# A change to a kernel

A Trainium2 kernel in raw Bass. Each change is traced through the code before it is run; then its result is given, and at the end why.

## The inputs

From the reference program:

~~~python
D_MODEL = 1024
BATCH = 1
SEQ = 1024
DEPTH = 1
GRID_W = 64
CTX_LEN = 256
HY_WIDTH = 512
HY_ORDER = 2
HY_COLS = (HY_ORDER + 1) * HY_WIDTH
S5_WIDTH = 512
S5_GROUP = 16
S5_GROUPS = S5_WIDTH // S5_GROUP
S5_STATE = 64
MIX_WIDTH = HY_WIDTH + S5_WIDTH
IN_COLS = HY_COLS + S5_WIDTH
SHORT_CONV = 3
POS_EMB_DIM = 33
FILTER_WIDTH = 64
FILTER_OUT = HY_ORDER * 2 * HY_WIDTH
DECAY_FAST = 0.3
DECAY_SLOW = 1.5
DECAY_TARGET = 1e-2
N_EXPERTS = 16
EXPERT_FF = 2816
CAPACITY_FACTOR = 2
N_MOD = 6
NORM_EPS = 1e-6
kernel_name = "hybrid_hyena_s5_ec_dit_block"
~~~

The reference program's inputs, by name, type and shape:

~~~text
x: float32 [1, 1024, 1024]
c: float32 [1, 1024]
ctx: float32 [1, 256, 1024]
c_ctx: float32 [1024]
mod_w: float32 [1, 1024, 6144]
mod_b: float32 [1, 6144]
norm1_g: float32 [1, 1024]
norm2_g: float32 [1, 1024]
w_in: float32 [1, 1024, 2048]
w_out: float32 [1, 1024, 1024]
conv_w: float32 [1, 3, 1536]
conv_b: float32 [1, 1536]
hy_w1: float32 [1, 33, 64]
hy_b1: float32 [1, 64]
hy_freq: float32 [1, 2, 64]
hy_w2: float32 [1, 64, 64]
hy_b2: float32 [1, 64]
hy_w3: float32 [1, 64, 2048]
hy_b3: float32 [1, 2048]
hy_bias: float32 [1, 2, 512]
s5_lam_re: float32 [1, 2, 32, 64]
s5_lam_im: float32 [1, 2, 32, 64]
s5_log_step: float32 [1, 2, 32]
s5_b_re: float32 [1, 2, 32, 64, 16]
s5_b_im: float32 [1, 2, 32, 64, 16]
s5_c_re: float32 [1, 2, 32, 16, 64]
s5_c_im: float32 [1, 2, 32, 16, 64]
s5_d: float32 [1, 512]
s5_glu_w: float32 [1, 512, 512]
s5_glu_b: float32 [1, 512]
router_w: float32 [1, 1024, 16]
ex_w_gate: float32 [1, 16, 1024, 2816]
ex_w_up: float32 [1, 16, 1024, 2816]
ex_w_down: float32 [1, 16, 2816, 1024]
final_g: float32 [1024]
~~~

## The kernel

This version passes the check below. Parts that the changes do not touch are left out, as marked.

~~~python
import math
from contextlib import ExitStack
import concourse.bass as bass
import numpy as np
from concourse import mybir
F32 = mybir.dt.float32
F32R = mybir.dt.float32r
I32 = mybir.dt.int32
U32 = mybir.dt.uint32
ALU = mybir.AluOpType
ACT = mybir.ActivationFunctionType
AX = mybir.AxisListType
P = 128
D = 1024
SEQ = 1024
CTX = 256
TOK = CTX + SEQ
KD = D // P
GRID = 64
HY = 512
HQ = HY // P
S5W = 512
NG, NP, NH = 32, 64, 16
PAIRS = NG // 2
T = 8
CH = TOK // T
CCH = CTX // T
XCH = SEQ // T
EPS = 1e-6
# ... lines 30 to 35 left out
NEXP = 2 * (T + 1)
LAGS = (2 * T - 1) * NH
ROWS = {"c": (0, 8), "c_ctx": (8, 8), "norm1": (16, 8), "conv": (24, 36), "conv_b": (60, 12),
        "d": (72, 4), "glu_b": (76, 4), "mod_b": (80, 16)}
NROWS = 96
def shape_constants():
# ... lines 42 to 55 left out
    inv = [fn(a).T / SEQ for a in (even, odd) for fn in (np.cos, np.sin)]
    out["dft_inverse"] = np.ascontiguousarray(np.stack([tiles(m) for m in inv])).astype(np.float32)
# ... lines 58 to 65 left out
    steps = np.concatenate([np.arange(T + 1), np.arange(T, -1, -1), np.arange(CH)])
# ... lines 67 to 69 left out
class Links:
    def __init__(self, eng, sem):
        self.eng, self.sem, self.n = eng, sem, 0
    def __call__(self, ins):
        self.n += 1
        ins.then_inc(self.sem, 1)
        self.eng.wait_ge(self.sem, self.n)
def bcast(ap, shape):
    return ap.unsqueeze(len(shape) - 1).to_broadcast(shape)
class Core:
    def __init__(self, nc, ctx, ins, consts, out):
        self.nc, self.ctx, self.i, self.c, self.out = nc, ctx, ins, consts, out
        self.base = -(-nc.sbuf_base // 32) * 32
        self.arena = ctx.enter_context(nc.sbuf_tensor("arena", [P, 206 * 256], F32))
        self.ps = ctx.enter_context(nc.psum_tensor("psum", [P, 8, 512], F32))
        a = self.arena
        kb = 256
        def at(first, n, start=0):
            return a[:, int((start + first) * kb):int((start + first) * kb) + int(n * kb)]
# ... lines 89 to 96 stand in the diff
        self.tmp = at(152, 24)
        self.bc = at(176, 20).rearrange("p (b n) -> p b n", b=5)
        small = at(196, 8)
        self.cols = small[:, 0:NROWS]
        self.mod_cols = small[:, 96:128].rearrange("p (j w) -> p j w", w=2)
        self.ident = small[:, 128:256]
        self.ones = small[:, 256:384]
        self.rstd = small[:, 384:400]
        self.inv_col = small[:, 400:404]
        self.scale1 = small[:, 404:420].rearrange("p (w k) -> p w k", w=2)
        self.gate_t = small[:, 420:436]
        self.idx_t = small[:, 436:452].bitcast(I32)
        self.idx_now = small[:, 452:453].bitcast(U32)
        self.inv_row = small[:, 512:1024]
        self.small = small
        self.extra = small[:, 1024:2048]
        s5p = at(204, 2)
        self.steps = s5p[:, 0:NEXP + CH]
# ... lines 115 to 120 left out
        self.mod_d = dram("scratch_mod", 4, D)
        self.z_u = nc.dram_tensor("scratch_u", (S5W, T, CH), F32).ap()
        self.z_y = nc.dram_tensor("scratch_y", (S5W, T, XCH), F32).ap()
        self.h2 = nc.dram_tensor("scratch_h2", (SEQ, D), F32).ap()
        self.moe = nc.dram_tensor("scratch_moe", (SEQ, D), F32).ap()
        self.stage_sems = []
    def over(self, name, first, n, dtype=F32R):
        return self.nc.alloc_sbuf_tensor_at(name, [P, n * 256], dtype, offset=self.base + first * 1024)[:, :]
    def sem(self, name):
        self.stage_sems.append(self.nc.alloc_semaphore(name=name))
        return self.stage_sems[-1]
# ... lines 132 to 136 left out
def prepare(k):
    nc, ps = k.nc, k.ps
    NC = 2 * PAIRS
    QA = 4
    NU, NSLOT = 24, 3
    tt, ts, stt = nc.vector.tensor_tensor, nc.vector.tensor_scalar, nc.vector.scalar_tensor_tensor
    sd = k.greg.rearrange("p (w j c) -> p w j c", w=2, j=8)
# ... lines 144 to 148 left out
    half = k.at(64, 4).rearrange("p (w c) -> p w c", w=2)
# ... lines 150 to 156 left out
    silu_c = k.at(136, 1).rearrange("p (k m) -> p k m", k=KD)
# ... lines 158 to 182 left out
    loaded, ready, turned, silu, colsd, hload, hmm, hready, sine, sload, rload, spread, sturned, bturned, brawd, ctd, bbd = (
        k.sem("a_" + n) for n in ("rows", "const", "turned", "silu", "cols", "hload", "hmm", "hready", "sine", "sload", "rload", "spread",
                                  "sturned", "bturned", "braw", "ct", "bbar"))
    used, ev, tr, rowput, kload, kmm, kf, absd, summed, asum, accd, amm, afree, sdr, own, pown, hybin = (
        k.sem("a_" + n) for n in ("used", "ev", "tr", "rowput", "kload", "kmm", "kf", "abs", "summed", "asum", "acc", "amm", "afree", "sd", "own", "pown", "hyb"))
    aready, adone, cn, otd, epd, bdd, str_, lmm, sev, put_in, put_out, put_lw = (
        k.sem("s_" + n) for n in ("aready", "adone", "cneg", "ot", "ep", "bd", "tr", "lmm", "ev", "put_in", "put_out", "put_lw"))
    dmm, cp, done = (k.sem("d_" + n) for n in ("mm", "cp", "done"))
    wgot = [k.sem(f"a_w{s}") for s in range(NSLOT)]
    biasin = [k.sem(f"a_bias{s}") for s in range(2)]
    dgot = [k.sem(f"d_got{s}") for s in range(2)]
    sput = [k.sem(f"d_put{s}") for s in range(2)]
    row_banks = (6, 0)
    def table(eng, link, out, q, d, cre, cim, first, sign, s0, s1):
        cols = slice(d * PAIRS + QA * q, d * PAIRS + QA * q + QA)
# ... lines 198 to 211 left out
    with nc.Block() as block:
        @block.sync
        def _(sp):
# ... lines 215 to 217 left out
            def unit(u):
# ... lines 219 to 221 left out
                sp.dma_start(wbuf[:, u % NSLOT], wmod[:, kk, c4 * 2 * D:(c4 + 1) * 2 * D]).then_inc(wgot[u % NSLOT], 16)
            def bias(c4):
                if c4 == 1:
                    sp.wait_ge(ready, 9)
                else:
                    sp.wait_ge(tr, 1)
# ... lines 228 to 230 left out
            def row_out(c4):
                sp.wait_ge(ev, c4 + 1)
# ... lines 233 to 242 left out
            def hyb(order):
                sp.wait_ge(absd, 8 * order + 7)
                sp.dma_start(fb[0:1, 0, 0, :], k.i["hy_bias"][0, order:order + 1, :]).then_inc(hybin, 16)
# ... lines 246 to 253 left out
            sp.dma_start(k.ident, k.c["identity"]).then_inc(loaded, 16)
# ... lines 255 to 556 left out
        def _(dve):
# ... lines 558 to 564 left out
            def kernel_rows(order, j):
# ... lines 566 to 576 left out
                tt(sd[:, 1, j, :], bw, fw, ALU.subtract).then_inc(kf, 1)
            def add_bias_tap(order):
                dve.wait_ge(amm, order + 1)
                dve.wait_ge(hybin, 16 * (order + 1))
                dve.wait_ge(kf, 8 * order + 8)
# ... lines 582 to 584 left out
                if order == 0:
                    nc.vector.reciprocal(k.inv_row, ps[:, 6, :]).then_inc(afree, 1)
                else:
                    nc.vector.reciprocal(k.inv_col, ps[:, 7, 0:HQ]).then_inc(afree, 1)
            def mod_row(c4):
# ... lines 590 to 592 left out
                tt(r, ps[:, 4, :], r, ALU.add).then_inc(ev, 1)
            def combine(g, pos):
# ... lines 595 to 600 left out
                if pair == 0:
                    tt(o[:, 2, :], b, h, ALU.subtract).then_inc(done, 1)
                else:
                    tt(o[:, 3, :], h, b, ALU.subtract).then_inc(done, 1)
# ... lines 605 to 610 left out
            def diagonals(q):
# ... lines 612 to 615 left out
                for w in range(2):
                    p = slice(NP * w, NP * w + NP)
                    for r in range(2):
                        src = bbar[p, r].rearrange("p (d a) h -> p d a h", d=2)[:, :, QA * q:QA * q + QA, :]
# ... lines 620 to 630 left out
            def steps1():
# ... lines 632 to 634 left out
                ts(w0, tau, float(T), None, ALU.mult).then_inc(aready, 1)
# ... lines 636 to 670 left out
            def modulation_columns():
                dve.wait_ge(tr, 1)
                r = ROWS["mod_b"][0]
                z = ps[:, 3, :].rearrange("p (b g r) -> p g b r", b=4, g=4)[:, :, :, 0:2]
                link(tt(k.mod_cols.rearrange("p (g b) w -> p g b w", g=4), z, bcast(k.cols[:, r:r + 16].rearrange("p (g b) -> p g b", g=4), [P, 4, 4, 2]), ALU.add))
                r = ROWS["norm1"][0]
                for w in range(2):
                    last = nc.vector.scalar_tensor_tensor(k.scale1[:, w, :], k.mod_cols[:, 8:16, w], 1.0, k.cols[:, r:r + 8], ALU.add, ALU.mult)
# ... lines 679 to 681 left out
            nc.vector.tensor_copy(k.cols, ps[:, 0, 0:NROWS]).then_inc(colsd, 1)
# ... lines 683 to 726 left out
            mod_row(2)
            states_table(2, 0)
            add_bias_tap(1)
            combine(4, 0)
            states_table(2, 1)
            combine(4, 1)
            diagonals(2)
            combine(5, 0)
            combine(5, 1)
            states_table(3, 0)
            combine(6, 0)
            states_table(3, 1)
            combine(6, 1)
            diagonals(3)
            combine(7, 0)
# ... lines 742 to 937 stand in the diff
    u = k.at(160, 16).rearrange("p (w c) -> p w c", w=8)
    mm, cp, own, done, inv, fin = k.sem(tag + "mm"), k.sem(tag + "cp"), k.sem(tag + "own"), k.sem(tag + "done"), k.sem(tag + "inv"), k.sem(tag + "fin")
    with nc.Block() as block:
        @block.sync
        def _(sp):
            for f in range(4):
                sp.dma_start(k.ring[:, f, :], k.c["dft_signal"][f].rearrange("p m k n -> p (m k n)")).then_inc(ring[f], 16)
                sp.dma_start(k.spec[:, :, f, :], k.spec_d[order, f].rearrange("p (a c) -> p a c", a=4)).then_inc(sgot[f], 16)
            for i in range(4):
                sp.wait_ge(mm, i + 1)
                sp.dma_start(k.ring[:, i, :], k.c["dft_inverse"][i].rearrange("p k n -> p (k n)")).then_inc(ring[i], 16)
        @block.tensor
        def _(pe):
            for f in range(4):
                pe.wait_ge(ring[f], 16)
# ... lines 953 to 958 left out
                last.then_inc(mm, 1)
            pe.wait_ge(done, 4)
            for n in range(8):
                par, tile = divmod(n, 4)
# ... lines 963 to 967 left out
                for cs in range(2):
                    m = k.ring[:, 2 * par + cs, :].rearrange("p (k n) -> p k n", k=4)
                    for kk in range(4):
                        a, b = m[:, kk, :], g[:, 2 * par + cs, kk, :]
                        a, b = (a[:, tile * P:(tile + 1) * P], b) if order == 0 else (b[:, tile * P:(tile + 1) * P], a)
                        last = nc.tensor.matmul(ps[:, n % 4, :], a, b, start=cs + kk == 0, stop=cs == 1 and kk == 3)
                last.then_inc(inv, 1)
        @block.scalar
        def _(act):
            for f in range(4):
                act.wait_ge(mm, f + 1)
                if f >= 2:
                    act.wait_ge(done, f - 1)
                nc.scalar.activation(half[:, f % 2, 0, :], ps[:, 4 * (f % 2) + 1, :], ACT.Copy)
                nc.scalar.activation(half[:, f % 2, 1, :], ps[:, 4 * (f % 2) + 3, :], ACT.Copy).then_inc(cp, 1)
        @block.vector
        def _(dve):
            link = Links(dve, own)
            tt = nc.vector.tensor_tensor
            for f in range(4):
# ... lines 988 to 990 left out
                co, so = half[:, f % 2, 0, :], half[:, f % 2, 1, :]
                re, um, reb, umb = (u[:, i, :] for i in range(4))
                tt(re, ps[:, b, :], co, ALU.add)
                tt(umb, ps[:, b, :], co, ALU.subtract)
                tt(um, ps[:, b + 2, :], so, ALU.add)
                link(tt(reb, ps[:, b + 2, :], so, ALU.subtract))
                for bar, (a, m) in enumerate(((re, um), (reb, umb))):
                    kre, kim = k.spec[:, 2 * bar, f, :], k.spec[:, 2 * bar + 1, f, :]
                    t0, t1, t2, t3 = (u[:, 4 + i, :] for i in range(4))
                    tt(t0, a, kre, ALU.mult)
# ... lines 1001 to 1003 left out
                    tt(a, t0, t1, ALU.add)
                    link(tt(m, t2, t3, ALU.subtract))
# ... lines 1006 to 1008 left out
                tt(g[:, 3, f, :], um, reb, ALU.subtract).then_inc(done, 1)
                dve.wait_ge(done, f + 1)
            for n in range(8):
                par, tile = divmod(n, 4)
                dve.wait_ge(inv, n + 1)
                if order == 0:
                    tt(k.v[:, n, :], ps[:, n % 4, :], k.x1[:, n, :], ALU.mult).then_inc(fin, 1)
# ... lines 1016 to 1018 left out
def s5(k):
    nc, ps = k.nc, k.ps
    NQ, A = 4, 4
# ... lines 1022 to 1029 left out
    smm, sev, angs, angc, sins, own, omm, oev, llgot, scand, std = (k.sem("q_" + n) for n in names)
    norm2 = k.at(164, 4)
    bgot = k.sem("q_rows")
    ugot, tgot, ogot, yput = ([k.sem(f"q_{n}{b}") for b in range(2)] for n in ("u", "in", "out", "put"))
    with nc.Block() as block:
        @block.sync
        def _(sp):
            src = k.z_u.rearrange("(g h) s j -> s h g j", h=NH)
            lsrc = k.s5_local.rearrange("a (w h) n -> w h a n", w=2)
            dst = k.z_y.rearrange("(g h) t j -> t h g j", h=NH)
            def load(q):
                b = q % 2
                sp.dma_start(et[b].rearrange("p r d a n -> p (r d a n)"), k.s5_in[q]).then_inc(tgot[b], 16)
                for s in range(T):
                    sp.dma_start(uc[b][NH * s:NH * s + NH, :, :], src[s, :, C * q:C * q + C, :]).then_inc(ugot[b], 16)
# ... lines 1045 to 1047 left out
            for w in range(2):
                for s in range(T):
                    sp.dma_start(ll[NH * s:NH * s + NH, :, w, :], lsrc[w, :, :, (T - 1 - s) * NH:(T - 1 - s) * NH + P]).then_inc(llgot, 16)
            for n, row in enumerate((k.G1, k.SH2, k.A2, k.G2)):
                sp.dma_start(k.bc[:, row, :], k.mod_d[n:n + 1, :].to_broadcast([P, D])).then_inc(bgot, 16)
            sp.dma_start(norm2, k.i["norm2_g"].to_broadcast([P, D])).then_inc(bgot, 16)
            sp.dma_start(k.bc[:, k.FG, :], k.i["final_g"].rearrange("(a n) -> a n", a=1).to_broadcast([P, D])).then_inc(bgot, 16)
# ... lines 1055 to 1061 left out
            for b in range(2):
                sp.wait_ge(yput[b], 16 * T * 2)
        @block.tensor
        def _(pe):
            def states(q):
                b = q % 2
                pe.wait_ge(tgot[b], 16 * (q // 2 + 1))
                pe.wait_ge(ugot[b], 16 * T * (q // 2 + 1))
# ... lines 1070 to 1085 left out
            def outputs(q):
                b = q % 2
                pe.wait_ge(ogot[b], 16 * (q // 2 + 1))
                if q == 0:
                    pe.wait_ge(llgot, 16 * 2 * T)
# ... lines 1091 to 1109 left out
        def _(act):
            def angles(q):
                cos, sin = arrays[q % 2][0:2]
                act.wait_ge(angs, q + 1)
                nc.scalar.activation(sin, sin, ACT.Sin, scale=TURN).then_inc(sins, 1)
# ... lines 1115 to 1137 left out
        def _(dve):
            link = Links(dve, own)
            tt, ts = nc.vector.tensor_tensor, nc.vector.tensor_scalar
            def angles(q):
# ... lines 1142 to 1145 left out
                for d in range(2):
                    cols = slice(d * PAIRS + A * q, d * PAIRS + A * q + A)
# ... lines 1148 to 1154 left out
            def factors(q):
                dec = arrays[q % 2][2]
                for d in range(2):
                    cols = slice(d * PAIRS + A * q, d * PAIRS + A * q + A)
# ... lines 1159 to 1186 left out
def glu_and_out(k):
    nc, ps = k.nc, k.ps
# ... lines 1189 to 1199 left out
    xhi, xlo, yhi, ylo, whi, wlo = (k.sem("g_" + n) for n in ("xhi", "xlo", "yhi", "ylo", "whi", "wlo"))
    loaded, pre, gel, mm, sig, fin, got, omm, own, xg, wgot, gwgot = (k.sem("g_" + n) for n in ("load", "pre", "gelu", "mm", "sig", "fin", "got", "omm", "own", "x", "w", "gw"))
    with nc.Block() as block:
        @block.sync
        def _(sp):
            sp.dma_start(yl, k.z_y.rearrange("(q p) t j -> p q (t j)", p=P)).then_inc(loaded, 16)
            for q in range(4):
                sp.dma_start(ul[:, q, :].rearrange("p (t j) -> p t j", t=T), k.z_u[q * P:(q + 1) * P, :, CCH:CH]).then_inc(loaded, 16)
            sp.dma_start(gw, k.i["s5_glu_w"].rearrange("l (q p) n -> p (l q) n", p=P)).then_inc(gwgot, 16)
            sp.dma_start(wo, k.i["w_out"].rearrange("l (q p) n -> p (l q) n", p=P)).then_inc(wgot, 16)
            sp.dma_start(x2, k.i["x"].rearrange("b (m p) n -> p (b m) n", p=P)).then_inc(xg, 16)
# ... lines 1211 to 1265 left out
        def _(pool):
            for kk in range(KD):
                pool.wait_ge(whi, kk + 1)
                nc.gpsimd.tensor_tensor(w_low[kk], wo[:, kk, :], w_high[kk].bitcast(F32), ALU.subtract).then_inc(wlo, 1)
# ... lines 1270 to 1300 left out
def route(k):
    nc, ps = k.nc, k.ps
# ... lines 1303 to 1305 left out
    sq = k.at(116, 4)
# ... lines 1307 to 1316 left out
    loaded, ss, mean, rt, hh, own, tr, tev, lmm, ex, atr, own3, ftr, exd = (k.sem("r_" + n) for n in ("load", "ss", "mean", "sqrt", "h2", "own", "tr", "tev", "lmm", "exp", "atr", "own3", "ftr", "exd"))
# ... lines 1318 to 1321 left out
        def _(sp):
            sp.dma_start(rw, k.i["router_w"].rearrange("l (k p) e -> p (l k) e", p=P)).then_inc(loaded, 16)
            for m in range(8):
                sp.wait_ge(hh, m + 1)
                sp.dma_start(k.h2[m * P:(m + 1) * P, :], h2[:, m % 3, :]).then_inc(put[m % 3], 16)
            sp.dma_start(k.moe.rearrange("(m p) n -> p m n", p=P), x2).then_inc(spilled, 16)
            for n in range(k.weights.NS):
                k.weights.load(sp, 0, n)
            for s in range(3):
                sp.wait_ge(put[s], 16 * len(range(s, 8, 3)))
            sp.wait_ge(spilled, 16)
        @block.scalar
        def _(act):
            for m in range(8):
                if m:
                    act.wait_ge(ss, m)
                nc.scalar.activation(sq, x2[:, m, :], ACT.Square, accum_out=k.rstd[:, m:m + 1]).then_inc(ss, 1)
            act.wait_ge(mean, 1)
            nc.scalar.activation(k.rstd[:, 0:8], k.rstd[:, 0:8], ACT.Sqrt).then_inc(rt, 1)
            for m in range(8):
                act.wait_ge(tr, m + 1)
                if m >= 2:
                    act.wait_ge(lmm, m - 1)
                nc.scalar.activation(h2t[:, m % 2, :], ps[:, 2 * (m % 2):2 * (m % 2) + 2, :].rearrange("p b n -> p (b n)"), ACT.Copy).then_inc(tev, 1)
            act.wait_ge(ex, 1)
            nc.scalar.activation(lg, lg, ACT.Exp).then_inc(exd, 1)
# ... lines 1348 to 1353 left out
        def _(pe):
            pe.wait_ge(loaded, 16)
            for m in range(8):
                pe.wait_ge(hh, m + 1)
                if m >= 2:
                    pe.wait_ge(tev, m - 1)
                for kk in range(KD):
                    last = nc.tensor.transpose(ps[:, 2 * (m % 2) + kk // 4, (kk % 4) * P:(kk % 4 + 1) * P], h2[:, m % 3, kk * P:(kk + 1) * P], k.ident)
                last.then_inc(tr, 1)
                if m:
                    logits(pe, m - 1)
            logits(pe, 7)
            pe.wait_ge(ex, 2)
            for m in range(4):
                last = nc.tensor.transpose(ps[0:NR, 5, m * P:(m + 1) * P], lg[:, 2 * m:2 * m + 2, :].rearrange("p h e -> p (h e)"), k.ident)
            last.then_inc(atr, 1)
            pe.wait_ge(ex, 3)
            for n, list_ in enumerate((vals, vrev, idf, irev)):
                last = nc.tensor.transpose(ps[:, 4, n * NR:(n + 1) * NR], list_, k.ident[0:NR, 0:NR])
            last.then_inc(ftr, 1)
# ... lines 1374 to 1420 left out
class Weights:
# ... lines 1422 to 1424 left out
    KH = KD // 2
    NS, NHI = 6, 3
# ... lines 1427 to 1429 left out
    def __init__(self, k):
        assert self.UNITS % self.NS == 0 and self.UNITS % self.NHI == 0
        self.raw = [k.over(f"w_raw{s}", 16 * s, 16, F32) for s in range(self.NS)]
        self.got = [k.ctx.enter_context(k.nc.semaphore(f"e_got{s}")) for s in range(self.NS)]
# ... lines 1434 to 1437 left out
    def load(self, eng, e, n):
        s, w = n % self.NS, self.elements(n)
        if n < self.DOWN:
            f0, cols = self.chunks[n // 4]
            k0 = self.KH * (n % 2)
            src = self.gate_up[n % 4 // 2][0, bass.ds(e, 1), :, k0:k0 + self.KH, f0:f0 + cols].rearrange("e p k f -> p (e k) f")
            dst = self.raw[s][:, 0:w].rearrange("p (k f) -> p k f", k=self.KH)
        else:
            d = n - self.DOWN
            src = self.down[d][0, bass.ds(e, 1)].rearrange("e p f n -> p (e f) n")
            dst = self.raw[s][:, 0:w].rearrange("p (f n) -> p f n", f=self.tiles[d])
        eng.dma_start(dst, src).then_inc(self.got[s], 16)
def experts(k):
    nc, ps = k.nc, k.ps
    wt = k.weights
    chunks, KH, NCW, FT, NS, NHI, UNITS, DOWN, tiles = wt.chunks, wt.KH, wt.NCW, wt.FT, wt.NS, wt.NHI, wt.UNITS, wt.DOWN, wt.tiles
    raw, got, elements = wt.raw, wt.got, wt.elements
# ... lines 1455 to 1477 left out
    def which(e):
        return bass.ds(e, 1)
    with nc.Block() as block:
        @block.sync
        def _(sp):
            def loads(e, first):
                for n in range(first, UNITS):
                    sp.wait_ge(used, multiplied(e, n - NS))
                    wt.load(sp, e, n)
            loads(0, NS)
            with sp.Fori(1, NE) as e:
                loads(e, 0)
        @block.gpsimd
        def _(pool):
            nc.gpsimd.memset(spare, 0.0).then_inc(spared, 1)
            nc.gpsimd.memset(zero, 0).then_inc(spared, 1)
            pool.wait_ge(spared, 2)
            nc.gpsimd.tensor_tensor(k.idx_now.bitcast(I32), k.idx_t[:, 0:1], zero, ALU.add).then_inc(idxr, 1)
            pool.wait_ge(idxr, 1)
            pool.indirect_dma_start(xe, None, k.h2, bass.IndirectOffsetOnAxis(ap=k.idx_now, axis=0)).then_inc(gat, 16)
            def tokens(e, last):
                if not last:
                    nc.gpsimd.tensor_tensor(idx_next.bitcast(I32), k.idx_t[:, bass.ds(e + 1, 1)], zero, ALU.add).then_inc(idxr, 1)
                    pool.wait_ge(idxr, 2 * e + 2)
                    pool.wait_ge(xtr, e + 1)
                    pool.wait_ge(spared, 2 * e + 2)
                    nc.gpsimd.tensor_tensor(spare, spare, spare, ALU.add).then_inc(spared, 1)
                    pool.indirect_dma_start(xe, None, k.h2, bass.IndirectOffsetOnAxis(ap=idx_next, axis=0)).then_inc(gat, 16)
                    pool.wait_ge(gat, e * 16 + 32)
                pool.wait_ge(yev, e + 2)
                if not last:
                    pool.wait_ge(spared, 2 * e + 3)
                    nc.gpsimd.tensor_tensor(spare, spare, spare, ALU.add).then_inc(spared, 1)
                pool.indirect_dma_start(k.moe, bass.IndirectOffsetOnAxis(ap=k.idx_now, axis=0), ye, None, compute_op=ALU.add).then_inc(put, 16)
                pool.wait_ge(put, e * 16 + 16)
                if not last:
                    nc.gpsimd.tensor_tensor(k.idx_now.bitcast(I32), idx_next.bitcast(I32), zero, ALU.add).then_inc(idxr, 1)
                    pool.wait_ge(idxr, 2 * e + 3)
            experts_of(pool, tokens)
        @block.tensor
        def _(pe):
# ... lines 1519 to 1523 left out
            def transpose_act(e, c):
# ... lines 1525 to 1527 left out
                for d in (2 * c, 2 * c + 1):
                    t = tiles[d]
                    cols = act_[:, 512 * (d % 2):512 * (d % 2) + P * t].rearrange("p (j i) -> p i j", i=t)
# ... lines 1531 to 1574 left out
        def _(act):
            def high_part(e, n):
                act.wait_ge(got[n % NS], e * (16 * UNITS // NS) + 16 * (n // NS + 1))
                act.wait_ge(used, multiplied(e, n - NHI))
                w = elements(n)
                nc.scalar.activation(high[n % NHI][:, 0:w], raw[n % NS][:, 0:w], ACT.Copy).then_inc(hi_done, 1)
# ... lines 1581 to 1606 left out
        def _(dve):
            def low_part(e, n):
                dve.wait_ge(hi_done, e * UNITS + n + 1)
                w = elements(n)
                nc.vector.tensor_tensor(low[n % NS][:, 0:w], raw[n % NS][:, 0:w], high[n % NHI][:, 0:w].bitcast(F32), ALU.subtract).then_inc(lo_done, 1)
# ... lines 1612 to 1640 left out
def finish(k):
# ... lines 1642 to 1644 left out
    sq = k.at(32, 4)
    ss, mean, rt, put, own = (k.sem("z_" + n) for n in ("ss", "mean", "sqrt", "put", "own"))
    outd, got = k.sem("z_out"), [k.sem(f"z_load{m}") for m in range(8)]
    with nc.Block() as block:
        @block.sync
        def _(sp):
            for m in range(8):
                sp.dma_start(x2[:, m, :], k.moe[m * P:(m + 1) * P, :]).then_inc(got[m], 16)
            for m in range(8):
                sp.wait_ge(put, m + 1)
                sp.dma_start(k.out[0, m * P:(m + 1) * P, :], o[:, m, :]).then_inc(outd, 16)
            sp.wait_ge(outd, 128)
        @block.scalar
        def _(act):
            for m in range(8):
                act.wait_ge(got[m], 16)
                if m:
                    act.wait_ge(rt, m)
                nc.scalar.activation(sq, x2[:, m, :], ACT.Square, accum_out=k.rstd[:, m:m + 1]).then_inc(ss, 1)
                act.wait_ge(mean, m + 1)
                nc.scalar.activation(k.rstd[:, m:m + 1], k.rstd[:, m:m + 1], ACT.Sqrt).then_inc(rt, 1)
        @block.vector
        def _(dve):
            link = Links(dve, own)
            for m in range(8):
                r = k.rstd[:, m:m + 1]
                dve.wait_ge(ss, m + 1)
                nc.vector.tensor_scalar(r, r, 1.0 / D, EPS, ALU.mult, ALU.add).then_inc(mean, 1)
                dve.wait_ge(rt, m + 1)
                link(nc.vector.reciprocal(r, r))
                dve.wait_ge(got[m], 16)
                nc.vector.scalar_tensor_tensor(o[:, m, :], x2[:, m, :], r, k.bc[:, k.FG, :], ALU.mult, ALU.mult).then_inc(put, 1)
# ... lines 1677 to 1680 left out
        k.weights = Weights(k)
# ... lines 1682 to 1707 left out
~~~

## The check

Each version is built for the chip and then run in the instruction-level simulator with its race detector on. The run must end, and the outputs must be finite and agree with the reference within bounds. A version can fail by a data race, a semaphore race, a deadlock, NaN or inf, wrong values, a read of memory that it has not written, or a refusal by the build. The simulator fills memory that was never written with NaN and refuses most reads of bytes that still belong to an earlier tile.

## Change 1, to the kernel above

~~~diff
--- before.py
+++ after.py
@@ -89,8 +89,8 @@
         self.at = at
         self.greg = at(0, 32)
         self.x2t = at(32, 16).rearrange("p (q t) -> p q t", q=HQ)
-        self.v = at(48, 16).rearrange("p (j c) -> p j c", j=8)
-        self.x1 = at(64, 16).rearrange("p (j c) -> p j c", j=8)
+        self.v = at(176, 16).rearrange("p (j c) -> p j c", j=8)
+        self.x1 = at(0, 16).rearrange("p (j c) -> p j c", j=8)
         self.h_high, self.h_low = (self.over(f"h_{n}", 48 + 40 * i, 40).rearrange("p (k t) -> p k t", k=KD) for i, n in enumerate(("high", "low")))
         self.spec = at(88, 32).rearrange("p (a f c) -> p a f c", a=4, f=4)
         self.ring = at(120, 32).rearrange("p (s n) -> p s n", s=4)
@@ -742,196 +742,272 @@
             combine(7, 1)
 def projection(k):
     nc, ps = k.nc, k.ps
-    NT = TOK // P
-    xin = k.at(0, 12).rearrange("p (s n) -> p s n", s=3)
-    xn = k.at(12, 8).rearrange("p (s n) -> p s n", s=2)
-    sq = k.at(20, 4)
-    got, ss, own_v, own_s, norm, tr, ev, tdone = k.sem("p_x"), k.sem("p_ss"), k.sem("p_dve"), k.sem("p_act"), k.sem("p_norm"), k.sem("p_tr"), k.sem("p_ev"), k.sem("p_sqrt")
-    h = k.over("p_h", 24, 8, F32).rearrange("p (s k t) -> p s k t", s=2, k=KD)
-    hhi, hlo, inv = k.sem("p_hhi"), k.sem("p_hlo"), k.sem("p_inv")
-    got3 = [k.sem(f"p_x{s}") for s in range(3)]
+    NT, NCT, NX = TOK // P, 16, 5
+    order = [(0, 0), (1, 0), (2, 0), (0, 1), (1, 1), (2, 1)] + [(c, s) for c in range(3, NCT) for s in range(3 if c >= 12 else 2)]
+    last_unit = {c: max(i for i, (x, _) in enumerate(order) if x == c) for c in range(NCT)}
+    spans = [(CTX, 512), (CTX + 512, 512), (0, CTX)]
+    tiles_of = [4, 8, NT]
+    late = {0: [4], 1: [5], 2: [6, 7], 4: [8], 6: [9]}
+    turns = {i: i - 11 for i in range(11, 27)}
+    xin = k.at(176, 4 * NX).rearrange("p (s n) -> p s n", s=NX)
+    xn = k.at(32, 8).rearrange("p (s n) -> p s n", s=2)
+    h = k.over("p_h", 40, 8, F32).rearrange("p (s k t) -> p s k t", s=2, k=KD)
+    sq = k.at(164, 4)
+    ubuf = k.at(164, 12)[:, 0:2 * TOK].rearrange("p (s n) -> p s n", s=2)
+    z_t = k.greg.rearrange("p (q t) -> p q t", q=2 * HQ)
+    got = [k.sem(f"p_x{s}") for s in range(NX)]
+    ss, mean, root, inv, norm, tr, ev, hhi, hlo = (k.sem("p_" + n) for n in ("ss", "mean", "root", "inv", "norm", "tr", "ev", "hhi", "hlo"))
+    mm, mid, conv, own, whi, wlo, vtr, vev = (k.sem("p_" + n) for n in ("mm", "mid", "conv", "own", "whi", "wlo", "vtr", "vev"))
+    uout = [k.sem(f"p_uout{s}") for s in range(2)]
     w_in = k.i["w_in"].rearrange("l (k p) n -> p (l k) n", p=P)
-    NW, NWH = 3, 3
+    NW = 3
     wraw = [k.over(f"p_wraw{s}", 128 + 8 * s, 8, F32).rearrange("p (k n) -> p k n", k=KD) for s in range(NW)]
     wlow = [k.over(f"p_wlow{s}", 128 + 8 * s, 8).rearrange("p (k n) -> p k n", k=KD) for s in range(NW)]
-    whigh = [k.over(f"p_whigh{s}", 152 + 4 * s, 4).rearrange("p (k n) -> p k n", k=KD) for s in range(NWH)]
-    whi, wlo = k.sem("p_whi"), k.sem("p_wlo")
+    whigh = [k.over(f"p_whigh{s}", 152 + 4 * s, 4).rearrange("p (k n) -> p k n", k=KD) for s in range(NW)]
     wgot = [k.sem(f"p_w{s}") for s in range(NW)]
-    def load_weights(sp, g):
-        sp.dma_start(wraw[g % NW], w_in[:, :, g * 256:(g + 1) * 256]).then_inc(wgot[g % NW], 16)
+    def half(slots, c):
+        return slots[(c // 2) % NW][:, :, (c % 2) * P:(c % 2 + 1) * P]
+    def out_of(c):
+        return z_t[:, c, :] if c < 8 else k.x2t[:, c - 8, :]
+    def rstd(ch):
+        return k.rstd[:, 2 * ch:2 * ch + 2]
     with nc.Block() as block:
         @block.sync
         def _(sp):
-            for n in range(NT):
-                if n >= 3:
-                    sp.wait_ge(norm, n - 2)
-                src = k.i["ctx"][0, n * P:(n + 1) * P, :] if n < 2 else k.i["x"][0, (n - 2) * P:(n - 1) * P, :]
-                sp.dma_start(xin[:, n % 3, :], src).then_inc(got3[n % 3], 16)
-            for g in range(NW):
-                load_weights(sp, g)
-        @block.scalar
-        def _(act):
-            def high_tile(n):
-                act.wait_ge(ev, n + 1)
-                nc.scalar.activation(k.h_high[:, :, n * P:(n + 1) * P], h[:, n % 2], ACT.Copy).then_inc(hhi, 1)
-            for n in range(NT):
-                act.wait_ge(got3[n % 3], 16 * (n // 3 + 1))
-                if n:
-                    act.wait_ge(ss, n)
-                nc.scalar.activation(sq, xin[:, n % 3, :], ACT.Square, accum_out=k.rstd[:, n:n + 1]).then_inc(ss, 1)
-                act.wait_ge(own_v, 1 + n)
-                nc.scalar.activation(k.rstd[:, n:n + 1], k.rstd[:, n:n + 1], ACT.Sqrt).then_inc(tdone, 1)
-                act.wait_ge(inv, n + 1)
-                if n >= 2:
-                    act.wait_ge(tr, n - 1)
-                nc.scalar.activation(xn[:, n % 2, :], xin[:, n % 3, :], ACT.Copy, scale=k.rstd[:, n:n + 1]).then_inc(norm, 1)
-                if n:
-                    high_tile(n - 1)
-            high_tile(NT - 1)
-        def evacuate(dve, n):
-            dve.wait_ge(tr, n + 1)
-            if n >= 2:
-                dve.wait_ge(hhi, n - 1)
-                dve.wait_ge(hlo, n - 1)
-            w = 1 if n < 2 else 0
-            for kk in range(KD):
-                last = nc.vector.tensor_scalar(h[:, n % 2, kk], ps[:, 2 * (n % 2) + kk // 4, (kk % 4) * P:(kk % 4 + 1) * P],
-                                               k.scale1[:, w, kk:kk + 1], k.mod_cols[:, kk, w:w + 1], ALU.mult, ALU.add)
-            last.then_inc(ev, 1)
-        @block.gpsimd
-        def _(pool):
-            for n in range(NT):
-                t = slice(n * P, (n + 1) * P)
-                pool.wait_ge(hhi, n + 1)
-                nc.gpsimd.tensor_tensor(k.h_low[:, :, t], h[:, n % 2], k.h_high[:, :, t].bitcast(F32), ALU.subtract).then_inc(hlo, 1)
-        @block.vector
-        def _(dve):
-            link = Links(dve, own_v)
-            for n in range(NT):
-                dve.wait_ge(ss, n + 1)
-                r = k.rstd[:, n:n + 1]
-                link(nc.vector.tensor_scalar(r, r, 1.0 / D, EPS, ALU.mult, ALU.add))
-                dve.wait_ge(tdone, n + 1)
-                nc.vector.reciprocal(r, r).then_inc(inv, 1)
-                if n:
-                    evacuate(dve, n - 1)
-            evacuate(dve, NT - 1)
-        @block.tensor
-        def _(pe):
-            for n in range(NT):
-                pe.wait_ge(norm, n + 1)
-                if n >= 2:
-                    pe.wait_ge(ev, n - 1)
-                for kk in range(KD):
-                    last = nc.tensor.transpose(ps[:, 2 * (n % 2) + kk // 4, (kk % 4) * P:(kk % 4 + 1) * P], xn[:, n % 2, kk * P:(kk + 1) * P], k.ident)
-                last.then_inc(tr, 1)
-    z_t = k.greg.rearrange("p (q t) -> p q t", q=2 * HQ)
-    ubuf = k.at(164, 12)[:, 0:2 * TOK].rearrange("p (s n) -> p s n", s=2)
-    mm, mid, conv, uout, own2 = k.sem("p_mm"), k.sem("p_mid"), k.sem("p_conv"), [k.sem(f"p_uout{s}") for s in range(2)], k.sem("p_own2")
-    NCT = 16
-    def half(slots, c):
-        return slots[(c // 2) % NW][:, :, (c % 2) * P:(c % 2 + 1) * P]
-    with nc.Block() as block:
-        @block.sync
-        def _(sp):
-            for g in range(NW, NCT // 2):
-                sp.wait_ge(mm, 2 * (g - NW) + 2)
-                load_weights(sp, g)
+            def tokens(n):
+                if n >= NX:
+                    sp.wait_ge(norm, n - NX + 1)
+                src = k.i["x"][0, n * P:(n + 1) * P, :] if n < 8 else k.i["ctx"][0, (n - 8) * P:(n - 7) * P, :]
+                sp.dma_start(xin[:, n % NX, :], src).then_inc(got[n % NX], 16)
+            def weights(g):
+                if g >= NW:
+                    sp.wait_ge(mm, last_unit[2 * (g - NW) + 1] + 1)
+                sp.dma_start(wraw[g % NW], w_in[:, :, g * 256:(g + 1) * 256]).then_inc(wgot[g % NW], 16)
+            for n in range(4):
+                tokens(n)
+            weights(0)
+            for n in range(4, 6):
+                tokens(n)
+            weights(1)
+            for n in range(6, NT):
+                tokens(n)
+            for g in range(2, NCT // 2):
+                weights(g)
             for q in range(HQ):
-                sp.wait_ge(conv, 12 + q + 1)
+                sp.wait_ge(conv, last_unit[12 + q] + 1)
                 sp.dma_start(k.z_u[q * P:(q + 1) * P].rearrange("p s k -> p (s k)"), ubuf[:, q % 2, :]).then_inc(uout[q % 2], 16)
             sp.wait_ge(uout[0], 32)
             sp.wait_ge(uout[1], 32)
         @block.tensor
         def _(pe):
-            for c in range(NCT):
+            def turn_tokens(n):
+                pe.wait_ge(norm, n + 1)
+                if n >= 2:
+                    pe.wait_ge(ev, n - 1)
+                for kk in range(KD):
+                    last = nc.tensor.transpose(ps[:, 4 + 2 * (n % 2) + kk // 4, (kk % 4) * P:(kk % 4 + 1) * P], xn[:, n % 2, kk * P:(kk + 1) * P], k.ident)
+                last.then_inc(tr, 1)
+            def turn_channels(m):
+                which, j = divmod(m, 8)
+                pe.wait_ge(conv, last_unit[4 * which + 3] + 1)
+                if m < 4:
+                    pe.wait_ge(ev, NT)
+                else:
+                    pe.wait_ge(vev, m - 3)
+                for q in range(HQ):
+                    src = z_t[:, which * HQ + q, :].rearrange("p (t r) -> p r t", r=2)[:, j // 4, (j % 4) * P:(j % 4 + 1) * P]
+                    last = nc.tensor.transpose(ps[:, 4 + m % 4, q * P:(q + 1) * P], src, k.ident)
+                last.then_inc(vtr, 1)
+            def product(i):
+                c, s = order[i]
                 pe.wait_ge(wlo, c + 1)
-                if c >= 2:
-                    pe.wait_ge(conv, c - 1)
-                b0 = 4 * (c % 2)
-                spans = [(CTX, 512), (CTX + 512, 512)] + ([(0, CTX)] if c >= 12 else [])
-                for b, (t0, n) in enumerate(spans):
-                    for kk in range(KD):
-                        o, t = ps[:, b0 + b, 0:n], slice(t0, t0 + n)
-                        nc.tensor.matmul(o, whigh[c % NWH][:, kk], k.h_high[:, kk, t], start=kk == 0, stop=False)
-                        nc.tensor.matmul(o, whigh[c % NWH][:, kk], k.h_low[:, kk, t], start=False, stop=False)
-                        last = nc.tensor.matmul(o, half(wlow, c)[:, kk], k.h_high[:, kk, t], start=False, stop=kk == KD - 1)
+                pe.wait_ge(hlo, tiles_of[s])
+                if i >= 4:
+                    pe.wait_ge(conv, i - 3)
+                t0, n = spans[s]
+                o, t = ps[:, i % 4, 0:n], slice(t0, t0 + n)
+                for kk in range(KD):
+                    nc.tensor.matmul(o, whigh[c % NW][:, kk], k.h_high[:, kk, t], start=kk == 0, stop=False)
+                    nc.tensor.matmul(o, whigh[c % NW][:, kk], k.h_low[:, kk, t], start=False, stop=False)
+                    last = nc.tensor.matmul(o, half(wlow, c)[:, kk], k.h_high[:, kk, t], start=False, stop=kk == KD - 1)
                 last.then_inc(mm, 1)
-        def out_of(c):
-            if c < 8:
-                return z_t[:, c, :]
-            return k.x2t[:, c - 8, :]
+            for n in range(4):
+                turn_tokens(n)
+            for i in range(len(order)):
+                product(i)
+                for n in late.get(i, []):
+                    turn_tokens(n)
+                if i in turns:
+                    turn_channels(turns[i])
         @block.scalar
         def _(act):
+            def squares(ch):
+                for n in (2 * ch, 2 * ch + 1):
+                    act.wait_ge(got[n % NX], 16 * (n // NX + 1))
+                    if n:
+                        act.wait_ge(ss, n)
+                    nc.scalar.activation(sq, xin[:, n % NX, :], ACT.Square, accum_out=k.rstd[:, n:n + 1]).then_inc(ss, 1)
+            def roots(ch):
+                act.wait_ge(mean, ch + 1)
+                nc.scalar.activation(rstd(ch), rstd(ch), ACT.Sqrt).then_inc(root, 1)
+            def scaled(n):
+                act.wait_ge(inv, n // 2 + 1)
+                if n >= 2:
+                    act.wait_ge(tr, n - 1)
+                nc.scalar.activation(xn[:, n % 2, :], xin[:, n % NX, :], ACT.Copy, scale=k.rstd[:, n:n + 1]).then_inc(norm, 1)
+            def high_tile(n):
+                act.wait_ge(ev, n + 1)
+                t0 = CTX + n * P if n < 8 else (n - 8) * P
+                nc.scalar.activation(k.h_high[:, :, t0:t0 + P], h[:, n % 2], ACT.Copy).then_inc(hhi, 1)
             def high_part(c):
                 act.wait_ge(wgot[(c // 2) % NW], 16 * (c // 2 // NW + 1))
-                if c >= NWH:
-                    act.wait_ge(mm, c - NWH + 1)
-                nc.scalar.activation(whigh[c % NWH], half(wraw, c), ACT.Copy).then_inc(whi, 1)
+                if c >= NW:
+                    act.wait_ge(mm, last_unit[c - NW] + 1)
+                nc.scalar.activation(whigh[c % NW], half(wraw, c), ACT.Copy).then_inc(whi, 1)
+            def middle(i):
+                c, s = order[i]
+                act.wait_ge(mm, i + 1)
+                if c == 8 and s == 0:
+                    act.wait_ge(tr, NT)
+                    act.wait_ge(hlo, NT)
+                r0, rb = ROWS["conv"][0], ROWS["conv_b"][0]
+                nc.scalar.activation(out_of(c)[:, 512 * s:512 * s + 512], ps[:, i % 4, :], ACT.Identity, bias=k.cols[:, rb + c:rb + c + 1], scale=k.cols[:, r0 + 12 + c:r0 + 13 + c]).then_inc(mid, 1)
+            squares(0)
+            squares(1)
+            roots(0)
+            scaled(0)
+            scaled(1)
+            roots(1)
+            scaled(2)
+            scaled(3)
+            squares(2)
             high_part(0)
+            for n in range(4):
+                high_tile(n)
+            roots(2)
+            scaled(4)
+            scaled(5)
+            squares(3)
             high_part(1)
-            for c in range(NCT):
-                if c + 2 < NCT:
-                    high_part(c + 2)
-                if c >= 12:
-                    continue
-                act.wait_ge(mm, c + 1)
-                r0, rb = ROWS["conv"][0], ROWS["conv_b"][0]
-                z = ps[:, 4 * (c % 2):4 * (c % 2) + 2, :].rearrange("p b n -> p (b n)")
-                nc.scalar.activation(out_of(c), z, ACT.Identity, bias=k.cols[:, rb + c:rb + c + 1], scale=k.cols[:, r0 + 12 + c:r0 + 13 + c]).then_inc(mid, 1)
+            high_tile(4)
+            roots(3)
+            high_part(2)
+            scaled(6)
+            high_tile(5)
+            scaled(7)
+            squares(4)
+            high_tile(6)
+            roots(4)
+            high_tile(7)
+            scaled(8)
+            middle(0)
+            middle(1)
+            middle(2)
+            middle(3)
+            high_part(3)
+            for i in range(4, len(order)):
+                c, s = order[i]
+                if i == 5:
+                    high_tile(8)
+                    scaled(9)
+                if i == 7:
+                    high_tile(9)
+                if c < 12:
+                    middle(i)
+                if i == last_unit[c] and c + NW < NCT:
+                    high_part(c + NW)
+        @block.gpsimd
+        def _(pool):
+            for n in range(NT):
+                t0 = CTX + n * P if n < 8 else (n - 8) * P
+                t = slice(t0, t0 + P)
+                pool.wait_ge(hhi, n + 1)
+                nc.gpsimd.tensor_tensor(k.h_low[:, :, t], h[:, n % 2], k.h_high[:, :, t].bitcast(F32), ALU.subtract).then_inc(hlo, 1)
         @block.vector
         def _(dve):
-            link = Links(dve, own2)
+            link = Links(dve, own)
+            def means(ch):
+                dve.wait_ge(ss, 2 * ch + 2)
+                nc.vector.tensor_scalar(rstd(ch), rstd(ch), 1.0 / D, EPS, ALU.mult, ALU.add).then_inc(mean, 1)
+            def inverses(ch):
+                dve.wait_ge(root, ch + 1)
+                nc.vector.reciprocal(rstd(ch), rstd(ch)).then_inc(inv, 1)
+            def evacuate(n):
+                dve.wait_ge(tr, n + 1)
+                if n >= 2:
+                    dve.wait_ge(hhi, n - 1)
+                    dve.wait_ge(hlo, n - 1)
+                w = 0 if n < 8 else 1
+                for kk in range(KD):
+                    last = nc.vector.tensor_scalar(h[:, n % 2, kk], ps[:, 4 + 2 * (n % 2) + kk // 4, (kk % 4) * P:(kk % 4 + 1) * P],
+                                                   k.scale1[:, w, kk:kk + 1], k.mod_cols[:, kk, w:w + 1], ALU.mult, ALU.add)
+                last.then_inc(ev, 1)
             def low_part(c):
-                if c < NCT:
-                    dve.wait_ge(whi, c + 1)
-                    nc.vector.tensor_tensor(half(wlow, c), half(wraw, c), whigh[c % NWH].bitcast(F32), ALU.subtract).then_inc(wlo, 1)
-            low_part(0)
-            low_part(1)
-            for c in range(12):
-                low_part(c + 2)
-                dve.wait_ge(mid, c + 1)
-                z = ps[:, 4 * (c % 2):4 * (c % 2) + 2, :].rearrange("p b (r t) -> p (b r) t", t=GRID)
-                o = out_of(c).rearrange("p (r t) -> p r t", t=GRID)
+                dve.wait_ge(whi, c + 1)
+                nc.vector.tensor_tensor(half(wlow, c), half(wraw, c), whigh[c % NW].bitcast(F32), ALU.subtract).then_inc(wlo, 1)
+            def neighbours(i):
+                c, s = order[i]
+                dve.wait_ge(mid, i + 1)
+                z = ps[:, i % 4, :].rearrange("p (r t) -> p r t", t=GRID)
+                o = out_of(c)[:, 512 * s:512 * s + 512].rearrange("p (r t) -> p r t", t=GRID)
                 r0 = ROWS["conv"][0]
                 link(nc.vector.scalar_tensor_tensor(o[:, :, 1:GRID], z[:, :, 0:GRID - 1], k.cols[:, r0 + c:r0 + c + 1], o[:, :, 1:GRID], ALU.mult, ALU.add))
                 nc.vector.scalar_tensor_tensor(o[:, :, 0:GRID - 1], z[:, :, 1:GRID], k.cols[:, r0 + 24 + c:r0 + 25 + c], o[:, :, 0:GRID - 1], ALU.mult, ALU.add).then_inc(conv, 1)
-            for q in range(HQ):
-                c = 12 + q
-                low_part(c + 2)
-                dve.wait_ge(mm, c + 1)
+            def inputs(i):
+                c, s = order[i]
+                q = c - 12
+                dve.wait_ge(mm, i + 1)
                 if q >= 2:
                     dve.wait_ge(uout[q % 2], 16)
                 o = ubuf[:, q % 2, :].rearrange("p (s k) -> p s k", s=T)
-                b0 = 4 * (c % 2)
-                nc.vector.tensor_copy(o[:, :, 0:CCH], ps[:, b0 + 2, 0:CTX].rearrange("p (k s) -> p s k", s=T))
-                z = ps[:, b0:b0 + 2, :].rearrange("p b (k s) -> p s (b k)", s=T)
-                nc.vector.tensor_copy(o[:, :, CCH:CH], z).then_inc(conv, 1)
-    tr, ev = k.sem("v_tr"), k.sem("v_ev")
-    with nc.Block() as block:
-        @block.tensor
-        def _(pe):
-            for n in range(16):
-                which, j = n % 2, n // 2
-                if n >= 4:
-                    pe.wait_ge(ev, n - 3)
-                for q in range(HQ):
-                    src = z_t[:, which * HQ + q, :].rearrange("p (t r) -> p r t", r=2)[:, j // 4, (j % 4) * P:(j % 4 + 1) * P]
-                    last = nc.tensor.transpose(ps[:, n % 4, q * P:(q + 1) * P], src, k.ident)
-                last.then_inc(tr, 1)
-        @block.vector
-        def _(dve):
-            for n in range(16):
-                which, j = n % 2, n // 2
-                dve.wait_ge(tr, n + 1)
+                n = spans[s][1]
+                k0 = CCH + 64 * s if s < 2 else 0
+                nc.vector.tensor_copy(o[:, :, k0:k0 + n // T], ps[:, i % 4, 0:n].rearrange("p (k s) -> p s k", s=T)).then_inc(conv, 1)
+            def keep(m):
+                which, j = divmod(m, 8)
+                dve.wait_ge(vtr, m + 1)
                 if which:
-                    nc.vector.tensor_tensor(k.x1[:, j, :], ps[:, n % 4, :], k.inv_row, ALU.mult).then_inc(ev, 1)
+                    dve.wait_ge(vtr, 8)
+                    nc.vector.tensor_tensor(k.x1[:, j, :], ps[:, 4 + m % 4, :], k.inv_row, ALU.mult).then_inc(vev, 1)
                 else:
-                    nc.vector.tensor_copy(k.v[:, j, :], ps[:, n % 4, :]).then_inc(ev, 1)
+                    nc.vector.tensor_copy(k.v[:, j, :], ps[:, 4 + m % 4, :]).then_inc(vev, 1)
+            means(0)
+            inverses(0)
+            means(1)
+            inverses(1)
+            low_part(0)
+            for n in range(4):
+                evacuate(n)
+            means(2)
+            inverses(2)
+            evacuate(4)
+            means(3)
+            low_part(1)
+            inverses(3)
+            low_part(2)
+            evacuate(5)
+            evacuate(6)
+            means(4)
+            inverses(4)
+            evacuate(7)
+            for i in range(len(order)):
+                c, s = order[i]
+                if i == 4:
+                    evacuate(8)
+                if i == 6:
+                    evacuate(9)
+                if c < 12:
+                    neighbours(i)
+                else:
+                    inputs(i)
+                if i == last_unit[c] and c + NW < NCT:
+                    low_part(c + NW)
+                if i - 1 in turns:
+                    keep(turns[i - 1])
 def long_conv(k, order):
     nc, ps = k.nc, k.ps
     tag = f"l{order}_"
-    g = k.greg.rearrange("p (a f c) -> p a f c", a=4, f=4)
+    g = k.at(48, 32).rearrange("p (a f c) -> p a f c", a=4, f=4)
     ring = [k.sem(tag + f"ring{s}") for s in range(4)]
     sgot = [k.sem(tag + f"spec{f}") for f in range(4)]
     half = k.at(152, 8).rearrange("p (b w c) -> p b w c", b=2, w=2)
~~~

### Trace

1. Hunks in order.
- Core moves `k.v` from 48 to 176 KB and `k.x1` from 64 to 0 KB, 16 KB each.
- `projection` becomes one block of 36 units. `xin` is at 176-196, `xn` at 32-40, `h` at 40-48, `sq` and `ubuf` at 164. Products use banks 0-3 and transposes use banks 4-7. Semaphores include mean, root, inv, norm, tr, ev, hhi, hlo, mm, mid, conv, vtr, vev, whi, wlo and uout. The separate v/x1 transpose block is gone.
- `long_conv` moves `g` from greg (0-32) to 48-80.

2. Unit numbers. `order` puts c0-c2 at units 0-5, with last units 3, 4, 5. c3 is 6-7, c7 is 14-15, c8 is 16-17 and c11 is 22-23. c12 is 24-26 and c15 is 33-35. `turns` maps i=11..26 to m=0..15.

3. Token loads. Token 5 reuses slot 0 after `norm` 1, and token 9 reuses slot 4 after `norm` 5. scaled(0) and scaled(4) are the last readers, since each square comes earlier on ACT. Thresholds are `16 * (n // NX + 1)`: 16 for tokens 0-4 and 32 for tokens 5-9. A slot's second load follows use of its first, so no semaphore has two DMAs in flight.

4. Statistics. squares writes column n and bumps ss. means(ch) waits ss 2ch+2, roots waits mean ch+1, inverses waits root ch+1, and scaled waits inv n//2+1. The last trip is ss 10, mean 5, root 5, inv 5. Each in-place hop crosses engines with a wait, so the stale same-engine read that the Trainium skill's Vector page warns of does not arise. `sq` rewrites are ordered by ss.

5. Can the opening deadlock? ACT reaches scaled(2), needing tr 1; PE gives it after norm 1. squares(2) needs token 5, issued after norm 1. high_part(0) frees DVE's low_part(0), and evacuate(0..3) then meets high_tile(0..3) and Pool's hlo. evacuate(3) needs hhi 2 and hlo 2, which ACT supplies before it waits ev 4.
Then roots(2), scaled(4), scaled(5) and squares(3) run; tokens 6 and 7 need norm 2 and 3.
product(0) needs wlo 1 and hlo 4, both available. PE then does turn_tokens(4), so ev 5 releases ACT's high_tile(4).

6. The next knot. DVE runs means(3), low_part(1) (ACT's high_part(1) already issued), inverses(3) (ACT's roots(3) follows high_tile(4)), then low_part(2), whose high_part(2) follows roots(3). weights(1) was issued before token 6.
product(1) has wlo 2, turn 5 gives evacuate(5), and product(2) has wlo 3 before turns 6 and 7. squares(4) needs tokens 8 and 9, with norm 4 and 5 met. high_tile(6) needs ev 7, which evacuate(6) gives ahead of means(4). roots(4) answers mean 5, and evacuate(7) follows inverses(4) before high_tile(7). No cycle.

7. Units 3-9. product(3) waits hlo 8; high_tile(7) and Pool supply it before middle(0) on ACT. high_part(3) waits mm 4, which is product(3), the last user of whigh[0]. product(4) needs conv 1 from neighbours(0).
turn 8 has norm 9; evacuate(8) at DVE i=4 feeds high_tile(8) at ACT i=5; scaled(9) waits tr 8. turn 9 follows product(6), which needs wlo 4 and conv 3. evacuate(9) at i=6 precedes high_tile(9) at i=7. No wait points backwards.

8. Are the weights safe? Low parts overwrite raw halves in place after whi. weights(3) waits mm 5 (c1 ends at unit 4, c0 at 3); weights(4) waits mm 8 (c3 ends at 7, c2 at 5). The last, weights(7), waits mm for c9: 20. high_part(15) at i=26 waits mm 27, and product(33) needs wlo 16, supplied by DVE at i=26.

9. PSUM. Product i reuses the bank of i-4 after conv i-3, and conv comes from the last DVE reader, itself behind ACT's mid. Token transposes alternate banks 4-5 and 6-7 and wait ev n-1, the evacuation of n-2. Channel transposes 0-3 wait ev 10; m=4 waits vev 1 and m=15 waits vev 12. The Trainium skill's PSUM page makes any two engines on one bank and quadrant an error; these waits keep them apart.

10. Does x2t collide with xn and h? middle for c8 waits `tr` 10 and `hlo` 10. tr 10 ends PE's reads of xn; hlo 10 ends Pool's reads of h and implies hhi 10. c9-c11 come later on ACT. Closed by `act.wait_ge(hlo, NT)`.

11. Does `v` overwrite live xin? The first keep(0) needs vtr 1. PE's turn_channels(0) waited ev 10, which followed tr 10 and norm 10, so every xin read is complete. PE has turn(0) between products 11 and 12, and DVE runs keep(0) after neighbours(12), so that wait is met.

12. Does `x1` overwrite z_t sources? z_t is 4 KB per channel tile, so 0-16 holds c0-c3, the source of `v`. keep(8) needs vtr 9 and also `dve.wait_ge(vtr, 8)`. TensorE matmuls complete in program order, so all eight v transposes are finished. x1 sources c4-c7 sit at 16-32, untouched. m=0 waits conv 8 (units 0-7) and m=8 waits conv 16, so sources are complete. keep(15) occurs at i=27, inside the loop.

13. Values. Tile n<8 goes to column CTX+128n with w=0; context tiles go to 0-255 with w=1. Span 0 needs tiles 0-3, span 1 tiles 4-7, span 2 the context tiles 8 and 9. Each 512-column unit is eight whole 64-wide rows, so the shifted taps do not cross units. inputs writes k0=32, 96 and 0, with counts 64, 64 and 32: exactly 160. q>=2 waits uout 16, and the q=2 output is issued only after its conv count, which follows that wait. The old order n%2 becomes m//8, with the same j and sources.

14. Is sq against ubuf safe? means(4) made DVE wait ss 10, long before unit 24 writes ubuf. Size is 2*1280*4 = 10 KB of 12.

15. long_conv. `g` 48-80 lies clear of x1 0-16, x2t 32-48, spec 88-120, ring 120-152, half 152-160, u 160-176 and v 176-192. It overlaps h_high, dead after projection. The order-0 product `tt(k.v..., k.x1...)` now keeps both operands clear of g.

16. bc shares 176-192 with v. Its visible loads are in s5, which is defined after long_conv, but the stage-call lines are left out. v is needed only until order 1's signal products. Whether prepare leaves needed data there is also not shown; all five bc rows are visibly loaded in s5.

17. Weighing: no printed line gives a fault. The riskiest new access is x1 over the z_t tiles, closed by `dve.wait_ge(vtr, 8)`; next is x2t over xn and h, closed in step 10. What remains is the unseen stage order for bc. The forecast is that the version passes.

Verdict before the run: it passes the check (chance of passing: 85 in 100).

### Result

The version passed the check. It also gave the right result on a Trainium2 chip.

## Why change 1 passed

A near version deadlocked:

~~~text
DeadlockException: Deadlock detected!
simulate(): machine quiescent with 11 timeline(s) still parked — deadlock:
  Core 0: ACT waits for DVE, DVE waits for ACT.
  The program has branches, so an instruction said to be still to come may never run.
  Core 0: ACT is stuck at I-2898 (Activation, kernel.py:861): p_ev (Sem117) is 8 and must be >= 9. DVE I-3149 (TensorScalarPtr, kernel.py:941) would add 1, but comes 11 instructions after I-3134, where DVE is stuck; 1 more instruction would add to it.
[cut]
~~~

From that version to this one:

~~~diff
--- before.py
+++ after.py
@@ -904,10 +904,11 @@
             middle(1)
             middle(2)
-            high_tile(8)
-            scaled(9)
             middle(3)
             high_part(3)
             for i in range(4, len(order)):
                 c, s = order[i]
+                if i == 5:
+                    high_tile(8)
+                    scaled(9)
                 if i == 7:
                     high_tile(9)
~~~

The likeliest place to break is the late context tiles on ACT and DVE. DVE runs `evacuate(8)` at `i == 4`, after `neighbours(3)`, which waits `mid` 4; only ACT's `middle(3)` brings `mid` to 4. In the passing version ACT issues `middle(3)` and `middle(4)` first, and `if i == 5:` comes before `high_tile(8)`, which waits `ev` 9. DVE can therefore finish `neighbours(3)` and reach `evacuate(8)`.

`evacuate(8)` itself needs `tr` 9. PE gives it after `product(4)`, and `norm` 9 comes from `scaled(8)`, before `middle(0)`. Its `hhi` and `hlo` thresholds are 7.

The near version put `high_tile(8)` and `scaled(9)` before `middle(3)`. The message shows ACT stuck on `p_ev`, 8 where 9 is needed, and names I-3149 as the add, 11 instructions past I-3134 where DVE is stuck. That fits `evacuate(8)`'s last instruction behind `neighbours(3)`. DVE's own wait is cut off; likely it is `mid` 4, held by ACT's unissued `middle(3)`.

The deciding rule comes from the code: a wait at the head of one engine's in-order stream must not need an increment that the other engine issues only after work from later in the first stream.

The trace in hindsight. The forecast was right. Step 7 decided it: "evacuate(8) at DVE i=4 feeds high_tile(8) at ACT i=5", the very placement whose earlier form deadlocked, though it never worked through the `mid` 4 dependence aloud. No step's conclusion proved false, though two details were loose: in step 5 `hlo` 2 comes from Pool, not ACT, and in step 9 the units of c12 to c15 have no `mid`, since `inputs` waits `mm` instead. The counts recheck: last units 3, 4, 5 for c0 to c2, `mm` 4 for high_part(3), `vev` 12 for m=15, 160 columns per `s` row of `ubuf`. Step 16 rested on left-out lines, the stage order around `k.bc` and what prepare leaves there; the pass settles that doubt for this program.

To carry over. When a software pipeline interleaves two engines' streams, check for each wait placed on one engine that every increment it needs comes on the other engine before any wait on later work of the first.
